# A change to a kernel

A Trainium2 kernel in raw Bass for eight cores. Each change is traced through the code before it is run; then its result is given, and at the end why.

## The inputs

From the reference program:

~~~python
D_MODEL = 1024
BATCH = 32
SEQ = 256
DEPTH = 2
DEC_BATCH = 8
DEC_SEQ = 4096
PAST_LEN = 256
GRID_W = 64
N_EVEN = (DEPTH + 1) // 2
N_ODD = DEPTH // 2
EPS = 1e-6
MLA_HEADS = 4
Q_LORA = 256
KV_LORA = 128
QK_NOPE = 128
QK_ROPE = 64
V_DIM = 128
MLA_WIDTH = MLA_HEADS * V_DIM
ROPE_THETA = 10000.0
Q_BLOCK = 128
POOL_WINDOWS = (2, 4, 8, 16)
POOL_GROUP = 128
POOL_WIDTH = len(POOL_WINDOWS) * POOL_GROUP
MIX_WIDTH_AB = MLA_WIDTH + POOL_WIDTH
SPLITS_AB = (Q_LORA, Q_LORA + KV_LORA, Q_LORA + KV_LORA + QK_ROPE,
             Q_LORA + KV_LORA + QK_ROPE + MLA_WIDTH,
             Q_LORA + KV_LORA + QK_ROPE + MLA_WIDTH + POOL_WIDTH)
IN_AB = Q_LORA + KV_LORA + QK_ROPE + MLA_WIDTH + 2 * POOL_WIDTH
CHUNK = 128
SGU_GROUPS = 4
C_WIDTH = D_MODEL
SGU_GROUP_DIM = C_WIDTH // SGU_GROUPS
IN_C = 3 * C_WIDTH
def setup_inputs(seed: int = 0) -> dict:
    key = jax.random.key(seed)
    ks = jax.random.split(key, 32)
    f32 = jnp.float32
    def nrm(k, shape, s=1.0):
        return jax.random.normal(k, shape, f32) * s
    def gain(k, shape):
        return 1.0 + 0.02 * jax.random.normal(k, shape, f32)
    D = D_MODEL
    return {
        "x_prompt": nrm(ks[0], (BATCH, SEQ, D)),
        "x_sample": nrm(ks[1], (DEC_BATCH, DEC_SEQ, D)),
        "cache_ckv": nrm(ks[2], (DEC_BATCH, N_EVEN, PAST_LEN, KV_LORA)),
        "cache_kpe": nrm(ks[3], (DEC_BATCH, N_EVEN, PAST_LEN, QK_ROPE)),
        "c": nrm(ks[4], (DEC_BATCH, D)),
        "c_ctx": nrm(ks[5], (D,)),
        "w_ada": nrm(ks[6], (DEPTH, D, 3 * D), 0.5 * D ** -0.5),
        "b_ada": nrm(ks[7], (DEPTH, 3 * D), 0.01),
        "norm_pre": gain(ks[8], (DEPTH, D)),
        "norm_post": gain(ks[9], (DEPTH, D)),
        "w_in_ap": nrm(ks[10], (N_EVEN, D, IN_AB), D ** -0.5),
        "q_norm": gain(ks[11], (N_EVEN, Q_LORA)),
        "w_uq": nrm(ks[12], (N_EVEN, Q_LORA, MLA_HEADS * (QK_NOPE + QK_ROPE)), Q_LORA ** -0.5),
        "kv_norm": gain(ks[13], (N_EVEN, KV_LORA)),
        "w_ukv": nrm(ks[14], (N_EVEN, KV_LORA, MLA_HEADS * (QK_NOPE + V_DIM)), KV_LORA ** -0.5),
        "w_pool": nrm(ks[15], (N_EVEN, len(POOL_WINDOWS), POOL_GROUP, POOL_GROUP), POOL_GROUP ** -0.5),
        "pool_scale": gain(ks[16], (N_EVEN, POOL_WIDTH)),
        "w_out_ap": nrm(ks[17], (N_EVEN, MIX_WIDTH_AB, D), MIX_WIDTH_AB ** -0.5),
        "w_in_c": nrm(ks[18], (N_ODD, D, IN_C), D ** -0.5),
        "sgu_ln_g": gain(ks[19], (N_ODD, C_WIDTH)),
        "sgu_ln_b": nrm(ks[20], (N_ODD, C_WIDTH), 0.01),
        "w_s": nrm(ks[21], (N_ODD, SGU_GROUPS, CHUNK, CHUNK), CHUNK ** -0.5),
        "b_s": gain(ks[22], (N_ODD, SGU_GROUPS, CHUNK)),
        "w_out_c": nrm(ks[23], (N_ODD, C_WIDTH, D), C_WIDTH ** -0.5),
    }
~~~

## The kernel

This version passes the check below. Parts that the changes do not touch are left out, as marked.

~~~python
import math
from contextlib import ExitStack
import numpy as np
import concourse.bass as bass
import concourse.mybir as mybir
from concourse.bass_utils import run_bass_kernel_spmd
F32 = mybir.dt.float32
BF16 = mybir.dt.bfloat16
AF = mybir.ActivationFunctionType
ALU = mybir.AluOpType
D = 1024
NCORES = 8
S_T = 4096
P_SEQ = 4
P_T = 256
PAST = 256
EPS = 1e-6
SM_SCALE = 192.0 ** -0.5
POOL_W = (2, 4, 8, 16)
QL0, KV0, KPE0, GA0, PI0, GB0 = 0, 256, 384, 448, 960, 1472
N_SB = S_T // 512
N_BLOCKS = N_SB + P_SEQ * P_T // 512
N_CACHED = (S_T + PAST) // 128
N_KEYS = N_CACHED + P_SEQ * P_T // 128
ARENA, ARENA_END = 16512, 229344
S_SLOTS = (1, 2)
def block(b):
    sample = b < N_SB
    return dict(b=b, sample=sample, j=0 if sample else 1, key0=4 * b if sample else N_CACHED + 4 * (b - N_SB))
def make_plan():
# ... lines 31 to 34 left out
    def stage(k, adds=None, slot=False, **kw):
        if slot:
            sl = ring[rot[0] % len(ring)]
            rot[0] += 1
            kw.update(sl=sl, sn=n["s%d" % sl])
            adds = dict(adds or {}, **{"s%d" % sl: 1})
        plan.append(dict(n, k=k, **kw))
        for name, by in (adds or {}).items():
            n[name] += by
        return plan[-1]
    def spots(k, last):
        return [(s["sl"], s["sn"] + 1) for s in plan if s["k"] == k][-last:]
    def norm1(b):
        stage("norm1", {"rs": 1, "sq": 4, "xn": 4}, **block(b))
    def norm2(b):
        stage("norm2", {"rs": 1, "sq": 4}, **block(b))
        sq_end[b] = n["sq"]
        if b + 1 < N_BLOCKS:
            stage("load1", sq_end=sq_end[b], **block(b + 1))
    def rows1(b):
        stage("scale1", t_sl=spots("trans1", 2) if b == 2 else (), **block(b))
        if b + 1 < N_BLOCKS:
            stage("loadT", **block(b + 1))
    sq_end = {}
    units = []
    for b in range(N_SB):
        for hp in range(2):
            units.append(dict(block(b), hp=hp, seq=0, steps=N_CACHED))
            if b < 2:
                units.append(dict(block(N_SB + b), hp=0, seq=hp, steps=2))
    flat = [(i, u, jk) for i, u in enumerate(units) for jk in range(u["steps"])]
    def scores(f):
        if f < len(flat):
            i, u, jk = flat[f]
            sl = s_slots[f % 2]
            stage("s", {"s%d" % sl: 1}, f=f, i=i, jk=jk, sl=sl, sn=n["s%d" % sl], first=jk == 0 and u["hp"] == 0 and u["seq"] == 0,
                  hp=u["hp"] if u["sample"] else jk, **{k: u[k] for k in ("b", "sample", "seq", "key0")})
    def trans1(b):
        for p in range(2):
            stage("trans1", {"t": 1}, slot=True, p=p, **block(b))
    def gates1(B):
        for p in range(2):
            stage("gate", {"g": 1}, slot=True, p=p, p_sl=(), **B)
    def pooled(b, u_sl, sb_sl):
        for p in range(2):
            stage("pool", {"p": 1}, slot=True, p=p, u_sl=u_sl[2 * b:2 * b + (3 if b + 1 < N_SB else 2)], g_sl=sb_sl[2 * b:2 * b + 2], **block(b))
    stage("setup")
    rot[0] = 0
    for j in range(2):
        stage("scb", slot=True, c=j)
    norm1(0)
    stage("ada0", slot=True)
    trans1(0)
    stage("ada0b")
    stage("ada0fin", slot=True)
    for sl, v in spots("trans1", 2):
        stage("evac1", sl=sl, sn=v - 1, p=int((sl, v) == spots("trans1", 1)[0]), **block(0))
    u_sl, sb_sl = [], []
    for b in range(N_BLOCKS):
        B = block(b)
        stage("prefetch1", **B)
        if b == 0:
            stage("load1", **block(2))
        t_sl = spots("trans1", 2) if b < 2 else ()
        for p in range(2):
            stage("k", {"rs": 1, "sq": 4, "kd": 1}, slot=True, p=p, t_sl=t_sl, **B)
        if b == 0:
            gates1(B)
            stage("foldq", slot=True)
            for p in range(4):
                stage("foldu", slot=True, p=p)
        for p in range(2):
            stage("u", {"u": 1}, slot=True, p=p, fold_sl=spots("foldu", 4), **B)
        u_sl = spots("u", 2 * N_BLOCKS)
        if b == 0:
            norm1(1)
            stage("loadT", **block(2))
        elif 2 <= b < N_BLOCKS - 1:
            rows1(b + 1)
        if b:
            gates1(B)
        stage("qt", {"qt": 1}, slot=True, **B)
        if b == 1:
            stage("cache", slot=True)
# ... lines 119 to 121 left out
        if b + 2 < N_BLOCKS:
            norm2(b + 2)
        p_sl = spots("pool", 2)
        for p in range(2, 4):
            stage("gate", {"g": 1}, slot=True, p=p, p_sl=spots("pool", 2), **B)
            sb_sl.append(spots("gate", 1)[0])
            if p == 3 and 1 <= b < N_BLOCKS - 1:
                stage("h1", g_sl=spots("gate", 1), **block(b + 1))
        if b == 0:
            trans1(1)
        elif b + 1 == N_BLOCKS:
            s_slots = (rot[0] % 4, (rot[0] + 1) % 4)
# ... lines 134 to 140 left out
        for p in range(3):
            stage("q", {"q": 1}, slot=True, p=p, qt_sl=spots("qt", 1), fold_sl=spots("foldq", 1), **B)
        stage("store1", {"st": 1}, sa_sl=spots("gate", 4)[:2], q_sl=spots("q", 3), p_sl=p_sl, sq_end=sq_end[N_BLOCKS - 1] if b == N_BLOCKS - 2 else 0, **B)
    stage("end1", p_sl=spots("pool", 2), q_sl=spots("q", 3))
    later, early = {}, {}
    def tail(f, queue=later):
        for k, i, u, h, fin in queue.pop(f, []):
            stage(k, {} if k == "on" else {"m": 1}, i=i, h=h, **u)
            if fin:
                stage("store2", {"tail": 1}, **u)
                if u["b"] + 2 < N_SB:
                    stage("load2", **block(u["b"] + 2))
    stage("load2", **block(1))
    n_ada = 0
    for f, (i, u, jk) in enumerate(flat):
# ... lines 156 to 164 left out
        if last:
            stage("o", {"o": 1}, i=i, **u)
            split = u["sample"] and u["b"] < 2
            gap = (3, 4, 5) if split else (5, 7, 9)
            if u["sample"]:
# ... lines 170 to 176 left out
        if f == 20:
            stage("b2", {"m": 1})
        if u["sample"] and jk in (10, 15, 20, 25) and f > 40 and n_ada < 32:
            stage("ada1", {"adad": 2}, i=n_ada)
            n_ada += 1
# ... lines 182 to 184 left out
    def out1(b, t, o_end=0, m_end=0):
        stage("a", {"rs": 1, "sq": 1, "a": 1}, slot=True, t=t, o_end=o_end, m_end=m_end, **block(b))
        return plan[-1]
    def out2(s):
        stage("a2", {"rs": 1, "sq": 1, "a2": 1, "z": 1}, psl=s["sl"], psn=s["sn"], prs=s["rs"], t=s["t"], **block(s["b"]))
        return plan[-1]
    def out3(s):
        stage("a3", {"a3": 1}, prs=s["rs"], t=s["t"], **block(s["b"]))
    def fin1(b, t):
        stage("d", {"rs": 1, "sq": 1, "d": 1}, slot=True, t=t, **block(b))
        return plan[-1]
    def fin2(s, add=True):
        stage("d2", {"d2": 1, "z": 1}, psl=s["sl"], psn=s["sn"], prs=s["rs"], t=s["t"], **block(s["b"]))
        s["z2"] = plan[-1]["z"]
        if add:
            fin3(s)
    def fin3(s):
        stage("d3", {"d3": 1}, z2=s["z2"], t=s["t"], **block(s["b"]))
    def trans3(b):
        for p in range(2):
            stage("trans3", {"h": 1}, slot=True, p=p, **block(b))
    def trans3t(t):
        stage("trans3t", slot=True, t=t, **block(0))
        return [(plan[-1]["sl"], plan[-1]["sn"] + 1)]
    def vals(b, t, t_sl=None):
        stage("v", {"rs": 1, "v": 1}, slot=True, t=t, t_sl=t_sl or spots("trans3", 2), **block(b))
        return plan[-1]
    def vnorm(s):
        stage("vn", {"vn": 1}, prs=s["rs"], t=s["t"], pv=s["v"], **block(s["b"]))
    def ug(b, c):
        stage("ug", {"ug": 1}, slot=True, c=c, **block(b))
    def sv(b, c):
        stage("sv", {"sv": 1}, slot=True, c=c, **block(b))
# ... lines 218 to 307 left out
def build_program():
    nc = bass.Bass("TRN2", target_bir_lowering=False)
    def din(name, shape):
        return nc.dram_tensor(name, list(shape), F32, kind="ExternalInput").ap()
    def dout(name, shape):
        return nc.dram_tensor(name, list(shape), F32, kind="ExternalOutput").ap()
# ... lines 314 to 355 left out
    q_d = nc.dram_tensor("q_d", [N_BLOCKS, 128, 6, 512], BF16, kind="Internal").ap()
    sa_d = nc.dram_tensor("sa_d", [N_BLOCKS, 128, 4, 512], F32, kind="Internal").ap()
    mix_d = nc.dram_tensor("mix_d", [N_BLOCKS, 128, 8, 512], BF16, kind="Internal").ap()
    gp_d = nc.dram_tensor("gp_d", [2, 2, D], F32, kind="Internal").ap()
    rs_d = nc.dram_tensor("rs_d", [N_BLOCKS, 512], F32, kind="Internal").ap()
    sc_d = nc.dram_tensor("sc_d", [2, D], F32, kind="Internal").ap()
    with ExitStack() as es:
        where = [ARENA]
        def at(name, shape, dt):
            size = int(np.prod(shape[1:])) * (4 if dt == F32 else 2)
            t = nc.alloc_sbuf_tensor_at("sb_" + name, list(shape), dt, offset=where[0])
            where[0] += -(-size // 32) * 32
            return t
# ... lines 369 to 383 left out
        Gc = [at("Gc%d" % l, [128, 8, 2], F32) for l in range(2)]
        Sc = [mod0[:, 0], mod1[:, 1]]
# ... lines 386 to 404 left out
        hT = at("hT", [128, 8, 512], BF16)
        W_k = at("W_k", [128, 8, 448], BF16)
# ... lines 407 to 471 left out
        PT = at("PT", [128, 4, D], BF16)
# ... lines 473 to 491 left out
        W_outc = at("W_outc", [128, 8, 1024], BF16)
        assert end1 <= ARENA_END and where[0] <= ARENA_END
        where[0] = early3
        x3a = at("x3a", [128, 4, D], F32)
# ... lines 496 to 511 left out
        m2 = at("m2", [128, 2, 512], F32)
        assert where[0] <= phase1 + 59456
        x3 = [x3a, x3b]
        mix3 = [mix3a, mix3b]
        gateP = [gateP0, gateP1]
        x1n = vn
        z = [z3[:], m2[:].rearrange("p i c -> p (i c)")]
        SL = [es.enter_context(nc.psum_tensor("ps_%d" % i, [128, 1024], F32)) for i in range(4)]
        SLb = [s[:].bitcast(BF16) for s in SL]
        O0, O1 = SL[(S_SLOTS[1] + 1) % 4], SL[(S_SLOTS[1] + 2) % 4]
        O_bank = [O0[:, 0:512], O0[:, 512:1024], O1[:, 0:512]]
        misc = O1[:, 512:1024]
        misc_b = SLb[(S_SLOTS[1] + 2) % 4][:, 1024:2048]
        def sem(name):
            return es.enter_context(nc.semaphore("s_" + name))
        full = [sem("full%d" % i) for i in range(4)]
        free = [sem("free%d" % i) for i in range(4)]
        full_o, free_o, full_m, free_m = sem("full_o"), sem("free_o"), sem("full_m"), sem("free_m")
        cond_in, small_in, pef_in, ident_in, foldq_in, foldu_in = sem("cond_in"), sem("small_in"), sem("pef_in"), sem("ident_in"), sem("foldq_in"), sem("foldu_in")
        wk_in, wga_in, wg_in, cache_in, wuv_in, ws_in = sem("wk_in"), sem("wga_in"), sem("wg_in"), sem("cache_in"), sem("wuv_in"), sem("ws_in")
        bands_in, w_out_in, w_inc_in, w_outc_in = sem("bands_in"), sem("w_out_in"), sem("w_inc_in"), sem("w_outc_in")
        adap_in, adad_in = [sem("adap_in%d" % i) for i in range(4)], [sem("adad_in%d" % i) for i in range(5)]
        ones_ok = sem("ones_ok")
        adap_done, mods_ok, ident2_in = sem("adap_done"), sem("mods_ok"), sem("ident2_in")
        sct_ok, mod0_ok = sem("sct_ok"), sem("mod0_ok")
        x_in = [sem("x_in%d" % i) for i in range(2)]
        xT_in, x1_in = sem("xT_in"), sem("x1_in")
        rs_out, rs_in, xr_ok, hT_ok, hTa_ok = sem("rs_out"), sem("rs_in"), sem("xr_ok"), sem("hT_ok"), sem("hTa_ok")
        ropeT_in, ropeK_in = sem("ropeT_in"), sem("ropeK_in")
        sq_ok, rstd_ok, eps_ok, dve_step = sem("sq_ok"), sem("rstd_ok"), sem("eps_ok"), sem("dve_step")
        xn_ok, kd_ok, q_ok, w_ok = sem("xn_ok"), sem("kd_ok"), sem("q_ok"), sem("w_ok")
        kv_out = sem("kv_out")
        mixp_out = sem("mixp_out")
        qpp_out, qpp_in = sem("qpp_out"), sem("qpp_in")
        sa_out, q_out, mixb_out, mixa_out = ([sem("%s%d" % (s, i)) for i in range(2)] for s in ("sa_out", "q_out", "mixb_out", "mixa_out"))
        q2_in = [sem("q2_in%d" % i) for i in range(2)]
        oln_ok, olT_ok = sem("oln_ok"), sem("olT_ok")
        adas_in = [sem("adas_in%d" % i) for i in range(4)]
        scb_in, sc_out, adad_ok, gp_ok, gp_out = sem("scb_in"), sem("sc_out"), sem("adad_ok"), sem("gp_ok"), sem("gp_out")
        x3_in = [sem("x3_in%d" % i) for i in range(2)]
        mix_in = [sem("mix_in%d" % i) for i in range(2)]
        gp_in = [sem("gp_in%d" % i) for i in range(2)]
        y_out = [sem("y_out%d" % i) for i in range(2)]
        x1_ok, x1n_ok, vg_ok, bn_ok, vn_ok, th_ok, m1_ok, g_ok, y_ok = (
            sem("x1_ok"), sem("x1n_ok"), sem("vg_ok"), sem("bn_ok"), sem("vn_ok"), sem("th_ok"), sem("m1_ok"), sem("g_ok"), sem("y_ok"))
        plan, total = make_plan()
        w_out_v = w_out_ap.rearrange("(k p) n -> p k n", p=128)
        w_inc_v = w_in_c.rearrange("(k p) n -> p k n", p=128)
        w_outc_v = w_out_c.rearrange("(k p) n -> p k n", p=128)
        def rows(b, t0, nt, src, dst=False):
            r0 = b * 512 + t0 * 128 if b < N_SB else (b - N_SB) * 512 + t0 * 128
            ap = (xs if b < N_SB else xp) if src == "x" else (ys if b < N_SB else yp)
            return ap[r0:r0 + nt * 128, :].rearrange("(t p) c -> p t c", p=128)
        def rows4(b):
            r0 = b * 512 if b < N_SB else (b - N_SB) * 512
            return (xs if b < N_SB else xp)[r0:r0 + 512, :].rearrange("(p t) c -> p t c", t=4)
        def cols(b):
            r0 = b * 512 if b < N_SB else (b - N_SB) * 512
            return (xsT if b < N_SB else xpT)[:, r0:r0 + 512].rearrange("(k p) t -> p k t", p=128)
        def key_tile(a, t):
            return (a["key0"] + t) * 128
        def O_acc(n_, width=129):
            return O_bank[n_ // 3][:, (n_ % 3) * 130:(n_ % 3) * 130 + width]
# ... lines 575 to 726 left out
        def tensor_program():
            e = nc.tensor
            def over_k(out, lhs, rhs, last):
                for kk in range(8):
                    ins = e.matmul(out, lhs(kk), rhs(kk), start=kk == 0, stop=kk == 7)
                if last is not None:
                    ins.then_inc(last)
            def modulate(i0, i1):
                for i in range(i0, i1):
                    e.wait_ge(adap_in[i // 2], 16)
                    for c in range(2):
                        ins = e.matmul(SL[2][0:2, c * 512:(c + 1) * 512], scT[:, i, :], ada_p[i // 2][:, i % 2, c * 512:(c + 1) * 512], start=i == 0, stop=i == 7)
                    ins.then_inc(adap_done if i < 7 else full[2])
            def last_product(a, k0, k1):
                for i in range(2):
                    for kk in range(k0, k1):
                        ins = e.matmul(SL[a["sl"]][:, i * 512:(i + 1) * 512], gT[:, kk, a["t"] * 128:(a["t"] + 1) * 128],
                                       W_outc[:, kk, i * 512:(i + 1) * 512], start=kk == 0, stop=kk == 7)
                return ins
            for a in plan:
                k = a["k"]
                if "sl" in a and k not in ("pv", "evac1"):
                    S, Sb, done = SL[a["sl"]], SLb[a["sl"]], full[a["sl"]]
                    if a["sn"]:
                        e.wait_ge(free[a["sl"]], a["sn"])
# ... lines 752 to 772 left out
                            ins = e.matmul(S[:, m * 512 + h * 128: m * 512 + (h + 1) * 128], W_uqT[:, h, m * 128:(m + 1) * 128],
                                           W_ukT[:, h, :], start=True, stop=True)
                    ins.then_inc(done)
                elif k == "foldu":
                    if a["p"] == 0:
                        e.wait_ge(foldu_in, 32)
                    for i in range(2):
                        c0 = (2 * a["p"] + i) * 128
                        for g in range(4):
                            ins = e.matmul(S[:, i * 512 + g * 128: i * 512 + (g + 1) * 128], W_piT[:, g, c0:c0 + 128], W_pool[:, g, :],
                                           start=True, stop=True)
                    ins.then_inc(done)
                elif k == "trans1":
                    if a["b"] == 0:
                        e.wait_ge(ident_in, 16)
                    e.wait_ge(xn_ok, 4 * (a["b"] + 1))
                    for c in range(4):
                        for t in range(4):
                            ins = e.transpose(Sb[:, (c * 4 + t) * 128:(c * 4 + t + 1) * 128],
                                              xn[:, t, (4 * a["p"] + c) * 128:(4 * a["p"] + c + 1) * 128], ident[:])
                    ins.then_inc(done)
                elif k == "k":
                    if a["b"] == 0:
                        e.wait_ge(wk_in, 16)
                    if a["b"] == 0 and a["p"] == 0:
                        for i in range(14):
                            e.matmul(S[:, 0:448], W_k[:, 0, 0:128], W_k[:, 1, :], start=True, stop=True)
                    for sl, v in a["t_sl"]:
                        e.wait_ge(free[sl], v)
                    for i in range(2):
                        t = 2 * a["p"] + i
                        for kk in range(8):
                            if a["b"] >= 2 and t == 0 and kk < 6:
                                e.wait_ge(hT_ok, 6 * (a["b"] - 2) + kk + 1)
                            elif a["b"] >= 2 and t == 0:
                                e.wait_ge(hTa_ok, 2 * (a["b"] - 2) + kk - 5)
                            ins = e.matmul(S[:, i * 512:i * 512 + 448], hT[:, kk, t * 128:(t + 1) * 128], W_k[:, kk, :], start=kk == 0, stop=kk == 7)
                    ins.then_inc(done)
                elif k == "u":
                    if a["u"] == 0:
                        for sl, v in a["fold_sl"]:
                            e.wait_ge(free[sl], v)
                    for i in range(2):
                        t = 2 * a["p"] + i
                        over_k(S[:, i * 512:(i + 1) * 512], lambda kk: hT[:, kk, t * 128:(t + 1) * 128], lambda kk: W_u[:, kk, :],
                               done if i else None)
                elif k == "gate":
                    if a["g"] == 0:
                        e.wait_ge(wga_in, 16)
                    if a["g"] == 2:
                        e.wait_ge(wg_in, 16)
                    for i in range(2):
                        c0 = (2 * a["p"] + i) * 128
                        over_k(S[:, i * 512:(i + 1) * 512], lambda kk: W_g[:, c0 // 512, kk, c0 % 512:c0 % 512 + 128], lambda kk: hT[:, kk, :], done if i else None)
                elif k == "qt":
                    e.wait_ge(kd_ok, 2 * (a["b"] + 1))
                    for t in range(4):
                        for n_, src in enumerate((qn[:, t, 0:128], qn[:, t, 128:256], ckv_aug[:, a["key0"] + t, 0:128],
                                                  kpe_bf[:, t].rearrange("p d c -> p (d c)"))):
                            ins = e.transpose(Sb[:, (t * 4 + n_) * 128:(t * 4 + n_ + 1) * 128], src, ident[:])
                    ins.then_inc(done)
                elif k == "cache":
                    e.wait_ge(cache_in, 48)
                    for c in range(2):
                        e.transpose(Sb[:, c * 128:(c + 1) * 128], ckv_aug[:, N_CACHED - 2 + c, 0:128], ident[:])
                        ins = e.transpose(Sb[:, (2 + c) * 128:(3 + c) * 128], sb_cache[:, c].rearrange("p d c -> p (d c)"), ident[:])
                    ins.then_inc(done)
                elif k == "pool":
# ... lines 841 to 845 left out
                    for i in range(2):
                        g = 2 * a["p"] + i
                        parts = []
                        for t in range(-1, 5):
                            first = t == 0 and b == 0 if a["sample"] else t % 2 == 0
                            last = t == 3 and b == N_SB - 1 if a["sample"] else t % 2 == 1
                            if not a["sample"] and t in (-1, 4) or b == 0 and t == -1 or b == N_SB - 1 and t == 4:
                                continue
                            if t == -1:
# ... lines 855 to 887 left out
                elif k == "s":
                    if a["first"] and a["sample"]:
                        e.wait_ge(q2_in[a["b"] % 2], 32 * (a["b"] // 2 + 1))
                    if a["f"] and not a["sample"]:
                        e.wait_ge(qpp_in, 16)
                    q_ = q2[:, a["b"] % 2] if a["sample"] else qb[:, a["b"] % 2]
# ... lines 894 to 908 left out
                elif k == "pv":
# ... lines 910 to 912 left out
                    P_ = PT[:, a["f"] % 4]
# ... lines 914 to 964 left out
                elif k == "trans3":
                    e.wait_ge(x1n_ok, 4 * (a["b"] + 1))
                    for c in range(4):
                        for t in range(4):
                            ins = e.transpose(Sb[:, (c * 4 + t) * 128:(c * 4 + t + 1) * 128],
                                              x1n[:, t, (4 * a["p"] + c) * 128:(4 * a["p"] + c + 1) * 128], ident[:])
                    ins.then_inc(done)
                elif k == "v":
                    if a["v"] == 0:
                        e.wait_ge(w_inc_in, 128)
                    for sl, v in a["t_sl"]:
                        e.wait_ge(free[sl], v)
                    for i in range(2):
                        over_k(S[:, i * 512:(i + 1) * 512], lambda kk: h1T[:, kk, a["t"] * 128:(a["t"] + 1) * 128],
                               lambda kk: W_inc[:, kk, D + i * 512:D + (i + 1) * 512], done if i else None)
                elif k == "ug":
                    for i in range(2):
                        c0 = i * 2 * D + a["c"] * 128
                        over_k(S[:, i * 512:(i + 1) * 512], lambda kk: W_inc[:, kk, c0:c0 + 128], lambda kk: h1T[:, kk, :],
                               done if i else None)
                elif k == "sv":
# ... lines 986 to 992 left out
                elif k == "d":
                    if a["d"] == 0:
                        e.wait_ge(w_outc_in, 128)
                    if a["t"] == 0 and "split" not in a:
                        e.wait_ge(g_ok, 8 * (a["b"] + 1))
                    if "split" in a:
# ... lines 999 to 1007 left out
                    for i in range(2):
                        over_k(S[:, i * 512:(i + 1) * 512], lambda kk: gT[:, kk, a["t"] * 128:(a["t"] + 1) * 128],
                               lambda kk: W_outc[:, kk, i * 512:(i + 1) * 512], done if i else None)
        def scalar_program():
            e = nc.scalar
            def square(out, src, scale, sq, col):
                if sq >= 2:
                    e.wait_ge(sq_ok, sq - 1)
                e.activation(out=out, in_=src, func=AF.Square, scale=scale, accum_out=col).then_inc(sq_ok)
            for a in plan:
                k = a["k"]
                r = a["rs"] % 8
                if k == "setup":
                    for dst, src in ((badac0, b_ada0), (badac1, b_ada1), (nprec, npre_c), (npostc, npost_c), (qnc, qnorm_c), (lngc, ln_gc),
                                     (lnbc, ln_bc), (psc, pscale_c)):
                        e.dma_start(out=dst[:], in_=src[:]).then_inc(small_in, 16)
                    e.dma_start(out=kvn_bc[:], in_=kvn.partition_broadcast(128)).then_inc(small_in, 16)
                    e.dma_start(out=id2[:], in_=id2_d[:]).then_inc(ident2_in, 16)
                    e.wait_ge(cond_in, 48)
                    e.activation(out=scT[:], in_=condc[:], func=AF.Silu).then_inc(sct_ok)
                elif k == "scb":
                    e.wait_ge(full[a["sl"]], a["sn"] + 1)
                    e.activation(out=sc0[:, a["c"]], in_=SL[a["sl"]][:], func=AF.Silu).then_inc(free[a["sl"]])
                elif k == "norm1":
                    e.wait_ge(x_in[a["b"]], 64)
                    for t in range(4):
                        square(junk1[:, (a["sq"] + t) % 2], (x1, x1b)[a["b"]][:, t, :], 1.0 / 32.0, a["sq"] + t, ms[:, r, t:t + 1])
                elif k == "norm2":
                    e.wait_ge(x1_in, 16 * (a["b"] - 1))
                    for t in range(4):
                        square(junk1[:, (a["sq"] + t) % 2], x1[:, t, :], 1.0 / 32.0, a["sq"] + t, ms[:, r, t:t + 1])
                elif k == "h1":
                    for sl, v in a["g_sl"]:
                        e.wait_ge(full[sl], v)
                    e.wait_ge(xr_ok, 8 * (a["b"] - 1))
                    for c in range(6, 8):
                        e.activation(out=hT[:, c, :], in_=xr[:, c, :], func=AF.Identity, scale=Gc[0][:, c, a["j"]:a["j"] + 1],
                                     bias=Sc[0][:, c, a["j"]:a["j"] + 1]).then_inc(hTa_ok)
                elif k == "ada0fin":
                    e.wait_ge(full[2], 1)
                    e.activation(out=ada_r[0:2, :], in_=SL[2][0:2, :], func=AF.Identity).then_inc(free[2])
                elif k == ("trans1" if a.get("b") else "evac1") and a["p"] == 0:
                    if a["b"] == 0:
                        e.wait_ge(mod0_ok, 1)
                    e.wait_ge(full[a["sl"]], a["sn"] + 1)
                    for c in range(4):
                        ins = e.activation(out=hT[:, c, :], in_=SLb[a["sl"]][:, c * 512:(c + 1) * 512], func=AF.Identity,
                                           scale=Gc[0][:, c, a["j"]:a["j"] + 1], bias=Sc[0][:, c, a["j"]:a["j"] + 1])
                    ins.then_inc(free[a["sl"]])
                elif k == "k":
                    e.wait_ge(full[a["sl"]], a["sn"] + 1)
                    for i in range(2):
                        for n_, (c0, w) in enumerate(((0, 256), (256, 128))):
                            s_ = a["sq"] + 2 * i + n_
                            square(junk1[:, s_ % 2, 0:w], SL[a["sl"]][:, i * 512 + c0:i * 512 + c0 + w], w ** -0.5, s_,
                                   ms[:, r, 2 * i + n_:2 * i + n_ + 1])
                elif k == "foldu" and a["p"] % 2 == 0:
                    e.wait_ge(full[a["sl"]], a["sn"] + 1)
                    e.activation(out=W_u[:, 2 * a["p"]:2 * a["p"] + 2, :].rearrange("p k c -> p (k c)"), in_=SL[a["sl"]][:],
                                 func=AF.Identity).then_inc(free[a["sl"]])
                elif k == "u":
                    e.wait_ge(full[a["sl"]], a["sn"] + 1)
                    u0 = (4 * a["b"] + 2 * a["p"]) % 12
                    e.activation(out=u_ring[:, u0:u0 + 2, :].rearrange("p t c -> p (t c)"), in_=SL[a["sl"]][:], func=AF.Identity).then_inc(free[a["sl"]])
                elif k == "gate":
                    p = a["p"]
                    e.wait_ge(full[a["sl"]], a["sn"] + 1)
                    if p < 2 and a["b"] >= 2:
                        e.wait_ge(sa_out[a["b"] % 2], 16 * (a["b"] // 2))
                    if p >= 2:
                        for sl, v in a["p_sl"]:
                            e.wait_ge(free[sl], v)
                    dst = sa[:, a["b"] % 2, 2 * p:2 * p + 2] if p < 2 else sb[:, 2 * p - 4:2 * p - 2]
                    e.activation(out=dst.rearrange("p t c -> p (t c)"), in_=SL[a["sl"]][:], func=AF.Silu).then_inc(free[a["sl"]])
                elif k == "q" and a["p"] < 2:
                    e.wait_ge(full[a["sl"]], a["sn"] + 1)
                    if a["b"] >= 2:
# ... lines 1085 to 1096 left out
                elif k == "trans3t":
                    e.wait_ge(full[a["sl"]], a["sn"] + 1)
                    for c in range(8):
                        ins = e.activation(out=h1T[:, c, a["t"] * 128:(a["t"] + 1) * 128], in_=SLb[a["sl"]][:, c * 128:(c + 1) * 128],
                                           func=AF.Identity, scale=Gc[1][:, c, 0:1], bias=Sc[1][:, c, 0:1])
                    ins.then_inc(free[a["sl"]])
                elif k == "trans3" and a["p"] == 0:
                    e.wait_ge(full[a["sl"]], a["sn"] + 1)
                    for c in range(4):
                        ins = e.activation(out=h1T[:, c, :], in_=SLb[a["sl"]][:, c * 512:(c + 1) * 512], func=AF.Identity,
                                           scale=Gc[1][:, c, a["j"]:a["j"] + 1], bias=Sc[1][:, c, a["j"]:a["j"] + 1])
                    ins.then_inc(free[a["sl"]])
                elif k == "v":
# ... lines 1110 to 1126 left out
        def vector_program():
            e = nc.vector
            steps = [0]
            def step(ins):
                ins.then_inc(dve_step)
                steps[0] += 1
            def after_step():
                e.wait_ge(dve_step, steps[0])
            def modulation(i):
                for j in range(2):
                    e.wait_ge(free[j], 1)
                e.wait_ge(adad_in[i // 2 if i < 7 else 4], 16)
                for j in range(2):
                    if i:
                        e.wait_ge(mods_ok, 2 * i - 1 + j)
                    e.scalar_tensor_tensor(out=ada_j0[:, j], in0=ada_d[i // 2][:, i % 2], scalar=1.0, in1=sc0[:, j], op0=ALU.mult, op1=ALU.mult,
                                           accum_out=mod0[:, 0, i, j:j + 1]).then_inc(mods_ok)
            for a in plan:
                k = a["k"]
                if "sl" in a:
                    S, Sb, sl, sn = SL[a["sl"]], SLb[a["sl"]], a["sl"], a["sn"]
                if k == "setup":
                    e.memset(ckv_aug[:, :, 128:130], 1.0)
# ... lines 1150 to 1154 left out
                elif k == "ada0fin":
# ... lines 1156 to 1160 left out
                    for j in range(2):
                        e.tensor_tensor(out=mod0[:, 1, :, j], in0=S[:, 0:16].rearrange("p (c j) -> p c j", j=2)[:, :, j], in1=badac0[:, 1], op=ALU.add)
                        ins = e.tensor_tensor(out=mod0[:, 0, :, j], in0=mod0[:, 0, :, j], in1=badac0[:, 0], op=ALU.add)
                    ins.then_inc(free[sl])
                    e.wait_ge(free[sl], sn + 1)
                    for j in range(2):
                        ins = e.scalar_tensor_tensor(out=Gc[0][:, :, j], in0=mod0[:, 1, :, j], scalar=1.0, in1=nprec[:, 0, :],
                                                     op0=ALU.add, op1=ALU.mult)
                    ins.then_inc(mod0_ok)
                    e.wait_ge(mod0_ok, 1)
                elif k == "foldq":
# ... lines 1172 to 1181 left out
                    e.wait_ge(free[sl], sn + 1)
                elif k == "foldu" and a["p"] % 2 == 1:
                    e.wait_ge(full[sl], sn + 1)
                    e.tensor_copy(out=W_u[:, 2 * a["p"]:2 * a["p"] + 2, :].rearrange("p k c -> p (k c)"), in_=S[:]).then_inc(free[sl])
                elif k == "scale1":
                    e.wait_ge(xT_in, 16 * (a["b"] - 1))
                    e.wait_ge(rs_in, 16 * (a["b"] - 1))
                    for sl2, v in a["t_sl"]:
                        e.wait_ge(full[sl2], v)
                    if a["b"] > 2:
                        e.wait_ge(hTa_ok, 2 * (a["b"] - 2))
                        e.wait_ge(hT_ok, 6 * (a["b"] - 2))
                    for c in (6, 7, 0, 1, 2, 3, 4, 5):
                        e.tensor_tensor(out=xr[:, c, :], in0=xT[:, c, :], in1=rstd_bc[:], op=ALU.mult).then_inc(xr_ok)
                elif k == "h1":
                    for sl2, v in a["g_sl"]:
                        e.wait_ge(full[sl2], v)
                    e.wait_ge(xr_ok, 8 * (a["b"] - 1))
                    for c in range(6):
                        e.tensor_scalar(out=hT[:, c, :], in0=xr[:, c, :], scalar1=Gc[0][:, c, a["j"]:a["j"] + 1],
                                        scalar2=Sc[0][:, c, a["j"]:a["j"] + 1], op0=ALU.mult, op1=ALU.add).then_inc(hT_ok)
                elif k == "norm1":
                    r = a["rs"]
                    e.wait_ge(rstd_ok, r + 1)
                    for t in range(4):
                        e.tensor_scalar(out=xn[:, t, :], in0=(x1, x1b)[a["b"]][:, t, :], scalar1=rstd[:, r % 8, t:t + 1], scalar2=None,
                                        op0=ALU.mult).then_inc(xn_ok)
                elif k == ("trans1" if a.get("b") else "evac1") and a["p"] == 1:
                    e.wait_ge(full[sl], sn + 1)
                    for c in range(4):
                        ins = e.tensor_scalar(out=hT[:, 4 + c, :], in0=Sb[:, c * 512:(c + 1) * 512], scalar1=Gc[0][:, 4 + c, a["j"]:a["j"] + 1],
                                              scalar2=Sc[0][:, 4 + c, a["j"]:a["j"] + 1], op0=ALU.mult, op1=ALU.add)
                    ins.then_inc(free[sl])
                elif k == "k":
                    p, r = a["p"], a["rs"]
                    sample = a["sample"]
                    if p == 0 and a["b"] == N_SB + 1:
                        e.wait_ge(kv_out, 32)
                    e.wait_ge(rstd_ok, r + 1)
                    for i in range(2):
                        t = 2 * p + i
                        e.tensor_scalar(out=qn[:, t, :], in0=S[:, i * 512:i * 512 + 256], scalar1=rstd[:, r % 8, 2 * i:2 * i + 1], scalar2=None,
                                        op0=ALU.mult)
                        dst = ckv_aug[:, a["key0"] + t, 0:128] if sample else ckv_f[:, t, :]
                        ins = e.scalar_tensor_tensor(out=dst, in0=S[:, i * 512 + 256:i * 512 + 384], scalar=rstd[:, r % 8, 2 * i + 1:2 * i + 2],
                                                     in1=kvn_bc[:], op0=ALU.mult, op1=ALU.mult)
                    pe = S[:].rearrange("p (t c) -> p t c", t=2)[:, :, 384:448]
                    dup = kpe_bf[:, 2 * p:2 * p + 2]
                    if sample:
                        if p == 0:
                            e.wait_ge(ropeK_in, 16 * (a["b"] + 1))
                        C, R = ropeK[:, 2 * p:2 * p + 2, 0:64], ropeK[:, 2 * p:2 * p + 2, 64:128]
                        half = lambda ap, h: ap[:, :, h * 32:(h + 1) * 32]
                        e.tensor_tensor(out=half(kt2[:, p], 0), in0=half(pe, 1), in1=half(R, 0), op=ALU.mult)
                        e.tensor_tensor(out=half(kt2[:, p], 1), in0=half(pe, 0), in1=half(R, 1), op=ALU.mult)
                        e.tensor_tensor(out=kt1[:, p], in0=pe, in1=C, op=ALU.mult).then_inc(free[sl])
                        e.wait_ge(free[sl], sn + 1)
                        e.tensor_tensor(out=dup, in0=kt1[:, p].unsqueeze(2).to_broadcast([128, 2, 2, 64]),
                                        in1=kt2[:, p].unsqueeze(2).to_broadcast([128, 2, 2, 64]), op=ALU.add).then_inc(kd_ok)
                    else:
                        for d in range(2):
# ... lines 1243 to 1250 left out
                elif k == "qt":
                    e.wait_ge(full[sl], sn + 1)
                    src = Sb.rearrange("p (t n c) -> p t n c", t=4, n=4)
                    k0 = a["key0"] * 128
                    for m in range(2):
                        e.tensor_copy(out=qnT[:, m, :].rearrange("p (t c) -> p t c", t=4), in_=src[:, :, m, :])
                    e.tensor_copy(out=ckvT[:, k0:k0 + 512].rearrange("p (t c) -> p t c", t=4), in_=src[:, :, 2, :])
                    e.tensor_copy(out=kpeT[:, k0:k0 + 512].rearrange("p (t c) -> p t c", t=4), in_=src[:, :, 3, :]).then_inc(free[sl])
                elif k == "cache":
                    k0 = (N_CACHED - 2) * 128
                    e.wait_ge(full[sl], sn + 1)
                    e.tensor_copy(out=ckvT[:, k0:k0 + 256], in_=Sb[:, 0:256])
                    e.tensor_copy(out=kpeT[:, k0:k0 + 256], in_=Sb[:, 256:512]).then_inc(free[sl])
                elif k == "pool":
                    b, p = a["b"], a["p"]
# ... lines 1266 to 1274 left out
                    ins.then_inc(free[sl])
                elif k == "q" and a["p"] == 2:
                    b = a["b"]
                    dst = qb[:, b % 2, 4:6]
# ... lines 1279 to 1281 left out
                    if a["sample"]:
# ... lines 1283 to 1290 left out
                        e.tensor_tensor(out=dst[:, 0], in0=qt[:, 0, 0, :], in1=qt[:, 1, 1, :], op=ALU.subtract).then_inc(q_ok)
                        e.tensor_tensor(out=dst[:, 1], in0=qt[:, 0, 1, :], in1=qt[:, 1, 0, :], op=ALU.add).then_inc(q_ok)
                    else:
                        e.tensor_copy(out=dst.rearrange("p i c -> p (i c)"), in_=S[:]).then_inc(free[sl])
# ... lines 1295 to 1360 left out
                elif k == "a2":
# ... lines 1362 to 1374 left out
                    e.wait_ge(free[a["psl"]], a["psn"] + 1)
                    e.tensor_tensor(out=x3[b % 2][:, t, :], in0=z[a["z"] % 2 if a["sv"] else 0], in1=x3[b % 2][:, t, :], op=ALU.add).then_inc(x1_ok)
                elif k == "a3":
                    b, t = a["b"], a["t"]
# ... lines 1379 to 1447 left out
                elif k == "d3":
                    b, t = a["b"], a["t"]
                    e.tensor_tensor(out=x3[b % 2][:, t, :], in0=z[a["z2"] % 2], in1=x3[b % 2][:, t, :], op=ALU.add).then_inc(y_ok)
        def gpsimd_program():
            e = nc.gpsimd
            def root(src, r, w):
                e.tensor_scalar(out=epsd[:, r % 8, 0:w], in0=src, scalar1=EPS, scalar2=None, op0=ALU.add).then_inc(eps_ok)
                e.wait_ge(eps_ok, r + 2)
                e.tensor_tensor(out=rstd[:, r % 8, 0:w], in0=epsd[:, r % 8, 0:w], in1=mhalf[:, 0:w], op=ALU.pow).then_inc(rstd_ok)
            for a in plan:
                k = a["k"]
                if k == "setup":
# ... lines 1460 to 1462 left out
                    e.dma_start(out=W_ukT[:], in_=w_ukT[:]).then_inc(foldq_in, 16)
                    e.dma_start(out=W_k[:], in_=w_k[:]).then_inc(wk_in, 16)
                elif k == "ada0":
                    e.wait_ge(adap_done, 6)
# ... lines 1467 to 1491 left out
                elif k == "end1":
# ... lines 1493 to 1498 left out
                    for kk in range(8):
                        e.dma_start(out=W_out[:, kk, :], in_=w_out_v[:, kk, :]).then_inc(w_out_in, 16)
                    for kk in range(8):
                        e.dma_start(out=W_inc[:, kk, :], in_=w_inc_v[:, kk, :]).then_inc(w_inc_in, 16)
                    for kk in range(8):
                        e.dma_start(out=W_outc[:, kk, :], in_=w_outc_v[:, kk, :]).then_inc(w_outc_in, 16)
                elif k in ("a", "a2", "d"):
                    e.wait_ge(sq_ok, a["sq"] + 1)
# ... lines 1507 to 1516 left out
def _host_constants():
    ident = np.eye(128, dtype=np.float32)
    T = 512
    bands = np.zeros((128, 4, 416), np.float32)
    t = np.arange(T)
    for g, w in enumerate(POOL_W):
        lo = np.clip(t - w // 2, 0, T)
        hi = np.clip(t + w - w // 2, 0, T)
        A = np.zeros((T, T), np.float64)
# ... lines 1526 to 1538 left out
    C = np.concatenate([np.cos(ar), np.cos(ac)], axis=1)
    S = np.concatenate([np.sin(ar), np.sin(ac)], axis=1)
# ... lines 1541 to 1543 left out
_NC_CACHE = {}
# ... lines 1545 to 1587 left out
    for core in range(ncores):
# ... lines 1589 to 1600 left out
def assemble(outs, ncores=NCORES, p_seq=P_SEQ):
    y_sample = np.stack([outs[i]["ys"] for i in range(ncores)], axis=0).astype(np.float32)
    y_prompt = np.concatenate([outs[i]["yp"].reshape(p_seq, P_T, D) for i in range(ncores)], axis=0).astype(np.float32)
    new_ckv = np.concatenate([outs[i]["nckv"].reshape(p_seq, 1, P_T, 128) for i in range(ncores)], axis=0).astype(np.float32)
    new_kpe = np.concatenate([outs[i]["nkpe"].reshape(p_seq, 1, P_T, 64) for i in range(ncores)], axis=0).astype(np.float32)
    return (y_prompt, y_sample, new_ckv, new_kpe)
def kernel(**inputs):
    in_maps = make_in_maps(**inputs)
    if "nc" not in _NC_CACHE:
        _NC_CACHE["nc"] = build_program()
    res = run_bass_kernel_spmd(_NC_CACHE["nc"], in_maps, core_ids=list(range(NCORES)))
    return assemble(res.results)
~~~

## The check

Each version is built for the chip and then run in the instruction-level simulator with its race detector on. The run must end, and the outputs must be finite and agree with the reference within bounds. A version can fail by a data race, a semaphore race, a deadlock, NaN or inf, wrong values, a read of memory that it has not written, or a refusal by the build. The simulator fills memory that was never written with NaN and refuses most reads of bytes that still belong to an earlier tile. The race detector takes semaphore waits and drains, with what follows from them, as order. Queue order serves between TensorE's matmuls and transposes, except in the row-tile case below; on another engine it does not order a compute instruction's write after an earlier compute instruction's read, whatever the distance. It also counts as data races, when nothing orders them, two engines on one PSUM bank and 32-partition quadrant, reads included; two matmuls from different row tiles of one tiling mode into one bank and quadrant; and two Pool instructions in which different Q7 cores both read or both write the same 16 partitions, the cores being counted from each operand's start partition. A wait on an engine's compute instruction covers its earlier compute instructions. Most reads of SBUF or PSUM bytes last written under another tensor's name are refused, padding included.

## Change 1, to the kernel above

~~~diff
--- before.py
+++ after.py
@@ -87,8 +87,9 @@
     trans1(0)
     stage("ada0b")
     stage("ada0fin", slot=True)
-    for sl, v in spots("trans1", 2):
-        stage("evac1", sl=sl, sn=v - 1, p=int((sl, v) == spots("trans1", 1)[0]), **block(0))
+    (sl0, v0), (sl1, v1) = spots("trans1", 2)
+    stage("evac1", sl=sl0, sn=v0 - 1, p=0, **block(0))
+    stage("evac1", sl=sl1, sn=v1 - 1, sl0=sl0, sn0=v0 - 1, p=1, **block(0))
     u_sl, sb_sl = [], []
     for b in range(N_BLOCKS):
         B = block(b)
@@ -536,6 +537,7 @@
         sct_ok, mod0_ok = sem("sct_ok"), sem("mod0_ok")
         x_in = [sem("x_in%d" % i) for i in range(2)]
         xT_in, x1_in = sem("xT_in"), sem("x1_in")
+        h0a_ok, h0d_ok = sem("h0a_ok"), sem("h0d_ok")
         rs_out, rs_in, xr_ok, hT_ok, hTa_ok = sem("rs_out"), sem("rs_in"), sem("xr_ok"), sem("hT_ok"), sem("hTa_ok")
         ropeT_in, ropeK_in = sem("ropeT_in"), sem("ropeK_in")
         sq_ok, rstd_ok, eps_ok, dve_step = sem("sq_ok"), sem("rstd_ok"), sem("eps_ok"), sem("dve_step")
@@ -797,16 +799,21 @@
                     if a["b"] == 0 and a["p"] == 0:
                         for i in range(14):
                             e.matmul(S[:, 0:448], W_k[:, 0, 0:128], W_k[:, 1, :], start=True, stop=True)
-                    for sl, v in a["t_sl"]:
+                    for sl, v in a["t_sl"] if a["b"] else ():
                         e.wait_ge(free[sl], v)
                     for i in range(2):
                         t = 2 * a["p"] + i
-                        for kk in range(8):
+                        order = range(8) if a["b"] else (4, 5, 0, 6, 7, 1, 2, 3)
+                        for kk in order:
+                            if a["b"] == 0 and t == 0:
+                                (sl0, v0), (sl1, v1) = a["t_sl"]
+                                by_chunk = ((h0a_ok, 1), (free[sl0], v0), (h0d_ok, 4), (h0d_ok, 5), (h0d_ok, 1), (h0d_ok, 2), (h0d_ok, 3), (free[sl1], v1))
+                                e.wait_ge(*by_chunk[kk])
                             if a["b"] >= 2 and t == 0 and kk < 6:
                                 e.wait_ge(hT_ok, 6 * (a["b"] - 2) + kk + 1)
                             elif a["b"] >= 2 and t == 0:
                                 e.wait_ge(hTa_ok, 2 * (a["b"] - 2) + kk - 5)
-                            ins = e.matmul(S[:, i * 512:i * 512 + 448], hT[:, kk, t * 128:(t + 1) * 128], W_k[:, kk, :], start=kk == 0, stop=kk == 7)
+                            ins = e.matmul(S[:, i * 512:i * 512 + 448], hT[:, kk, t * 128:(t + 1) * 128], W_k[:, kk, :], start=kk == order[0], stop=kk == order[7])
                     ins.then_inc(done)
                 elif k == "u":
                     if a["u"] == 0:
@@ -1050,9 +1057,11 @@
                     if a["b"] == 0:
                         e.wait_ge(mod0_ok, 1)
                     e.wait_ge(full[a["sl"]], a["sn"] + 1)
-                    for c in range(4):
+                    for c in range(4 if a["b"] else 2):
                         ins = e.activation(out=hT[:, c, :], in_=SLb[a["sl"]][:, c * 512:(c + 1) * 512], func=AF.Identity,
                                            scale=Gc[0][:, c, a["j"]:a["j"] + 1], bias=Sc[0][:, c, a["j"]:a["j"] + 1])
+                        if a["b"] == 0 and c == 0:
+                            ins.then_inc(h0a_ok)
                     ins.then_inc(free[a["sl"]])
                 elif k == "k":
                     e.wait_ge(full[a["sl"]], a["sn"] + 1)
@@ -1206,7 +1215,14 @@
                     for t in range(4):
                         e.tensor_scalar(out=xn[:, t, :], in0=(x1, x1b)[a["b"]][:, t, :], scalar1=rstd[:, r % 8, t:t + 1], scalar2=None,
                                         op0=ALU.mult).then_inc(xn_ok)
-                elif k == ("trans1" if a.get("b") else "evac1") and a["p"] == 1:
+                elif k == "evac1" and a["p"] == 1:
+                    e.wait_ge(full[a["sl0"]], a["sn0"] + 1)
+                    e.wait_ge(full[sl], sn + 1)
+                    for c in (4, 5, 6, 7, 2, 3):
+                        src = SLb[a["sl0"]][:, c * 512:(c + 1) * 512] if c < 4 else Sb[:, (c - 4) * 512:(c - 3) * 512]
+                        e.tensor_scalar(out=hT[:, c, :], in0=src, scalar1=Gc[0][:, c, 0:1], scalar2=Sc[0][:, c, 0:1],
+                                        op0=ALU.mult, op1=ALU.add).then_inc(h0d_ok if c != 7 else free[sl])
+                elif k == "trans1" and a["b"] and a["p"] == 1:
                     e.wait_ge(full[sl], sn + 1)
                     for c in range(4):
                         ins = e.tensor_scalar(out=hT[:, 4 + c, :], in0=Sb[:, c * 512:(c + 1) * 512], scalar1=Gc[0][:, 4 + c, a["j"]:a["j"] + 1],
~~~

### Trace

1. The hunks in order.
   - make_plan: the loop over `spots("trans1", 2)` becomes two explicit `evac1` stages. The second also carries `sl0`/`sn0`, the slot of the first.
   - Semaphores: two new ones, `h0a_ok` and `h0d_ok`.
   - TensorE `k`: for block 0 the slot waits give way to one wait per chunk at t == 0, and the contraction runs as 4,5,0,6,7,1,2,3 with start/stop moved to match.
   - ScalarE `evac1` p=0: two chunks instead of four; chunk 0 increments `h0a_ok`.
   - VectorE `evac1` p=1: chunks 4,5,6,7 from its own slot, then 2,3 from the other slot. Each increments `h0d_ok`, except chunk 7, which increments `free[sl]`. The old branch stays for `trans1` with b nonzero.

2. Slots. The ring's definition lies in the omitted lines 31 to 34. `rot[0] = 0` is followed by two `scb` stages, then `ada0`. VectorE waits `free[j]` for j in 0, 1, and `modulate` uses `SL[2]` and `full[2]`, so the first three slots are 0, 1, 2. `s_slots = (rot[0] % 4, ...)` indicates four slots in rotation. Hence `trans1(0)` p=0 takes slot 3 with sn=0, and p=1 takes slot 0 with sn=1, since `scb` c=0 used it once. `ada0fin` takes slot 1 with sn=1, `k` of block 0 takes slots 2 (sn=1) and 3 (sn=1), and `gates1` takes 0 and 1.

3. Plan hunk. `spots` returns (3, 1), (0, 2) in plan order. The first `evac1` has sl=3, sn=0, p=0; the second sl=0, sn=1, sl0=3, sn0=0, p=1. The old expression gave the same p values, because `spots("trans1", 1)[0]` is the last one. `dict(n, k=k, **kw)` accepts the new names; they are spelled unlike the counters `s0` to `s3`. On TensorE, `k not in ("pv", "evac1")` still keeps `evac1` out of the slot wait.

4. Do ScalarE and VectorE now collide in slot 3? Each slot is [128, 1024] F32, or 4 KiB per partition and two banks. `SLb` views it as 2048 bf16 columns, so one bank holds 1024 of them. ScalarE reads chunks 0 and 1, columns 0 to 1023, the first bank. VectorE reads `SLb[a["sl0"]][:, c * 512:(c + 1) * 512]` for c=2,3, columns 1024 to 2047, the second bank. The Trainium skill's PSUM page puts the collision at bank by quadrant and reports different banks as clean. The split falls exactly on the boundary.

5. Producers of those reads. VectorE waits `full[3] >= 1` and `full[0] >= 2`; each is raised by the last transpose of its `trans1` stage. The next increment of `full[3]` is from `k` p=1, which TensorE issues only after the chunk waits of p=0, so no other increment can meet the wait early. ScalarE keeps its `full[3] >= 1`.

6. Scale and bias. VectorE's `ada0fin` writes `mod0[:, 0, :, j]`, increments `free[sl]` and waits `e.wait_ge(free[sl], sn + 1)`. It then writes `Gc[0]` and waits `e.wait_ge(mod0_ok, 1)` before `evac1`. Columns 2 and 3 come from the same whole-row instructions as 4 to 7. ScalarE waits `mod0_ok` itself. The operands are one PSUM bf16 input, `[P,1]` F32 scalars in SBUF and bf16 output in SBUF; one PSUM tensor input is within the PSUM page's limit.

7. Semaphore values. VectorE order: chunk 4 → h0d 1, 5 → 2, 6 → 3, 7 → `free[0]` = 2, chunk 2 → h0d 4, chunk 3 → 5. ScalarE: chunk 0 → `h0a_ok` 1, chunk 1 → `free[3]` = 1, because the trailing `ins.then_inc(free[a["sl"]])` lands on the last instruction. Every instruction carries one increment.
   `by_chunk` entries: 0 (h0a,1), 1 (free[3],1), 2 (h0d,4), 3 (h0d,5), 4 (h0d,1), 5 (h0d,2), 6 (h0d,3), 7 (free[0],2). Taken in the loop's order 4,5,0,6,7,1,2,3, each wait is met by exactly the instruction that writes that chunk, or by a later one on the same engine. Each new semaphore has a single incrementing engine. ScalarE and VectorE queues are strict FIFO by the Trainium skill's TensorE page, so the threshold of each wait names one instruction.

8. `free[3]` now fires before VectorE has read chunks 2 and 3. Can TensorE overwrite slot 3 too soon? The next writer is `k` p=1, whose own wait for the slot is only `free[3] >= 1`. Before it, TensorE passed `(h0d_ok, 5)` at t == 0 of p=0, and h0d 5 is the completion of chunk 3, which follows chunk 2. The matmuls of p=1 are issued after that wait, so both VectorE reads are finished. The early release does no harm.

9. Slot 0 is released at chunk 7, after 4, 5 and 6, and chunks 2 and 3 do not read it. `gate` p=0 waits `free[0] >= 2`. Slot 0's release is complete.

10. Accumulation. For block 0, `order` is the tuple, so start is on chunk 4 and stop on chunk 3, all eight appearing once. For other blocks, `range(8)` gives order[0]=0 and order[7]=7, as before. t=1,2,3 of block 0 use the same order without waits, and TensorE has already passed all eight. The 14 warm-up products in slot 2 come before the real group, whose first matmul has start set and overwrites. The i=0 and i=1 outputs lie in separate banks.

11. Other readers and the next writer of `hT`. `gate` and `u` of block 0 come later in TensorE's queue, after all the waits. For block 1, `trans1` p=0 on ScalarE rewrites chunks 0 to 3, of which 2 and 3 were VectorE's writes. Is that ordered? ScalarE waits `full` of `trans1(1)`, which TensorE issues after h0d 5 and after the block-0 matmuls that read `hT`. This covers both the write-after-write and the write-after-read. VectorE's part of block 1 has the same kind of wait.

12. `xn` for block 1 is written by VectorE in `norm1(1)`. That comes after VectorE's `full[0] >= 2`, whose increment follows every transpose of `trans1(0)`, so the reads of `xn` are covered as previously.

13. Can a cycle form? TensorE in `k` p=0 needs ScalarE and VectorE `evac1`. Those need `trans1(0)` and `ada0fin`, all earlier in TensorE's stages. VectorE's wait for slot 3 is on a transpose issued before the one for slot 0. Nothing that `evac1` needs lies after `k`.

14. Block 1's `k` still runs `for sl, v in a["t_sl"] if a["b"] else ()`, that is, both slots of `trans1(1)`. ScalarE's `range(4 if a["b"] else 2)` keeps four chunks, and VectorE's old loop remains under `k == "trans1" and a["b"]`. Blocks from 2 on use `hT_ok`/`hTa_ok` unchanged, their condition on kk untouched. Semaphores in the printed list number a little above one hundred, against the 256 on the core, of which some are reserved.

15. Omitted parts of gpsimd_program and scalar_program show no printed use of the new names; no verdict is drawn from them. No fault remains. The riskiest new access is VectorE's late read of slot 3's second bank after ScalarE has released `free[3]`. It is closed by the wait `(h0d_ok, 5)` that TensorE passes before `k` p=1 writes there. The forecast is that the version passes.

Verdict before the run: it passes the check (chance of passing: 93 in 100).

### Result

The version passed the check. It also gave the right result on a Trainium2 chip.

## Why change 1 passed

A near version failed with a data race:

~~~text
PsumBankConflict: PSUM bank conflict (core 0): DVE READ(ps_3) and the earlier Activation READ(ps_3) both use PSUM bank 7, partitions 0-31, and nothing orders them: the earlier instruction is Activation instruction #21 and engine DVE is only synchronized with Activation instructions through #18.
Prior Instruction I-16185 : ACT Activation out=[dt.bfloat16@sb_hT_77_set+1024:[[4096, 128], [1, 512]]] in=[dt.bfloat16@ps_3_set+1024:[[2048, 128], [1, 512]], dt.float32@sb_mod0_56_set+4:[[32, 128], [1, 1]], dt.float32@sb_Gc0_58_set+4:[[16, 128], [1, 1]], 0] func=ActivationFunctionType.Identity  update:S[s_free3]++1
[cut]
~~~

From that version to this one:

~~~diff
--- before.py
+++ after.py
@@ -804,9 +804,9 @@
                     for i in range(2):
                         t = 2 * a["p"] + i
-                        order = range(8) if a["b"] else (4, 5, 0, 6, 1, 7, 2, 3)
+                        order = range(8) if a["b"] else (4, 5, 0, 6, 7, 1, 2, 3)
                         for kk in order:
                             if a["b"] == 0 and t == 0:
                                 (sl0, v0), (sl1, v1) = a["t_sl"]
-                                by_chunk = ((h0a_ok, 1), (h0a_ok, 2), (free[sl0], v0), (h0d_ok, 4), (h0d_ok, 1), (h0d_ok, 2), (h0d_ok, 3), (free[sl1], v1))
+                                by_chunk = ((h0a_ok, 1), (free[sl0], v0), (h0d_ok, 4), (h0d_ok, 5), (h0d_ok, 1), (h0d_ok, 2), (h0d_ok, 3), (free[sl1], v1))
                                 e.wait_ge(*by_chunk[kk])
                             if a["b"] >= 2 and t == 0 and kk < 6:
@@ -1058,8 +1058,8 @@
                         e.wait_ge(mod0_ok, 1)
                     e.wait_ge(full[a["sl"]], a["sn"] + 1)
-                    for c in range(4 if a["b"] else 3):
+                    for c in range(4 if a["b"] else 2):
                         ins = e.activation(out=hT[:, c, :], in_=SLb[a["sl"]][:, c * 512:(c + 1) * 512], func=AF.Identity,
                                            scale=Gc[0][:, c, a["j"]:a["j"] + 1], bias=Sc[0][:, c, a["j"]:a["j"] + 1])
-                        if a["b"] == 0 and c < 2:
+                        if a["b"] == 0 and c == 0:
                             ins.then_inc(h0a_ok)
                     ins.then_inc(free[a["sl"]])
@@ -1219,6 +1219,6 @@
                     e.wait_ge(full[a["sl0"]], a["sn0"] + 1)
                     e.wait_ge(full[sl], sn + 1)
-                    for c in (4, 5, 6, 7, 3):
-                        src = SLb[a["sl0"]][:, 1536:2048] if c == 3 else Sb[:, (c - 4) * 512:(c - 3) * 512]
+                    for c in (4, 5, 6, 7, 2, 3):
+                        src = SLb[a["sl0"]][:, c * 512:(c + 1) * 512] if c < 4 else Sb[:, (c - 4) * 512:(c - 3) * 512]
                         e.tensor_scalar(out=hT[:, c, :], in0=src, scalar1=Gc[0][:, c, 0:1], scalar2=Sc[0][:, c, 0:1],
                                         op0=ALU.mult, op1=ALU.add).then_inc(h0d_ok if c != 7 else free[sl])
~~~

The likeliest place to break is slot 3, which ScalarE and VectorE now evacuate together for block 0, with no wait between their reads. The rule comes from the check and the message: two engines on one PSUM bank and quadrant need an order, reads included. The Trainium skill's PSUM page says such read pairs also collide on silicon, while different banks run clean.

A chunk is 512 bf16 columns, so a 2 KiB bank holds two. `for c in range(4 if a["b"] else 2)` keeps ScalarE on columns 0 to 1023, one bank. `for c in (4, 5, 6, 7, 2, 3)` gives VectorE columns 1024 to 2047, the other.

The near version used `3` in the ScalarE loop and gave VectorE only chunk 3 of that slot. Its message fits: the earlier Activation reads `ps_3_set+1024`, writes `sb_hT_77_set+1024` and updates `s_free3`. That is chunk 2, in bank 7. The DVE read of `ps_3` in bank 7 is likely chunk 3; its instruction is cut off.

ScalarE raises `free[3]` after chunk 1, before VectorE's reads of that slot are known to be done. TensorE's `(h0d_ok, 5)` keeps the `k` p=1 product from overwriting them.

The trace in hindsight. The forecast was right. Step 4 decided it: it placed ScalarE's columns 0 to 1023 and VectorE's 1024 to 2047 in different banks, which is where the near version differs. Step 8 closed the early release of `free[3]`.



The recount agrees: slots 3 and 0 with sn 0 and 1, `h0d_ok` reaching 5, `free[0]` reaching 2, and 106 semaphores. Step 2 inferred the ring, whose definition is left out, from printed lines; the message's `ps_3` supports slot 3. Steps 6 and 13 rest partly on left-out lines of `ada0fin`; the simulator pass settles that its race detector found no race there and that the run ended. The separate chip run gave the right result.

To carry over. When a PSUM evacuation is split between two engines with no wait between them, turn each engine's column range into banks using the view's element size, and check that no bank and quadrant falls to both, reads included.
